# Hybrid state-space, convolution, attention and product-key expert network on one core

A Trainium2 kernel in Tile, and a series of changes to it. Each change is traced through the code, then its result is given.

The kernel runs a hybrid network over 16 meta columns and 256 sequence columns, held feature-major in `h`. Weights are packed in `wall` in the order of use; `load_to` brings them in by DMA, `_split` makes high and low F32R halves, and `wtile` hands them out one after another, so that `mm3` forms each product from three TensorE matmuls. `mixer` interleaves the remaining convolution and gate projections, listed in `rest`, with the steps of the generator `ssd`, and then normalises and gates `ys` in `gate`. PSUM banks come from the tags `mm`, `ax` and `acc`, and work that should follow the next products is queued in `self.later` and issued by `flush`. Tile derives all semaphores from the order in which the code reads and writes each tile, and reuses a slot of a tag once its earlier tile has been read for the last time.

## The inputs

The reference program's inputs, by name, type and shape:

~~~text
x: float32 [1, 256, 1024]
meta_tokens: float32 [16, 1024]
norm_mix_w: float32 [1, 1024]
w_in: float32 [1, 1024, 5136]
ssd_conv_w: float32 [1, 4, 2048]
ssd_conv_b: float32 [1, 2048]
ssd_dt_bias: float32 [1, 16]
ssd_A_log: float32 [1, 16]
ssd_D: float32 [1, 16]
ssd_norm_w: float32 [1, 1024]
conf_conv_w: float32 [1, 31, 1024]
conf_conv_b: float32 [1, 1024]
conf_ln_g: float32 [1, 1024]
conf_ln_b: float32 [1, 1024]
w_out: float32 [1, 2048, 1024]
norm_ffn_w: float32 [1, 1024]
peer_w_query: float32 [1, 1024, 2048]
peer_sub_keys_1: float32 [1, 8, 128, 128]
peer_sub_keys_2: float32 [1, 8, 128, 128]
peer_w_down: float32 [1, 16384, 1024]
peer_w_up: float32 [1, 16384, 1024]
norm_final_w: float32 [1024]
meta_tokens_2: float32 [16, 1024]
rel_bias_2: float32 [32, 16]
ln_ffn1_2: float32 [2, 1024]
ffn1_wi_2: float32 [2, 1024, 5632]
ffn1_wo_2: float32 [2, 2816, 1024]
ln_mix_2: float32 [2, 1024]
w_out_2: float32 [2, 1024, 1024]
ln_ffn2_2: float32 [2, 1024]
ffn2_wi_2: float32 [2, 1024, 5632]
ffn2_wo_2: float32 [2, 2816, 1024]
a_w_in_2: float32 [1, 1024, 3072]
a_qk_norm_2: float32 [1, 2, 64]
a_lambda_2: float32 [1, 4, 64]
a_subln_2: float32 [1, 128]
b_w_in_2: float32 [1, 1024, 584]
b_latent_norm_2: float32 [1, 2, 256]
b_w_uq_2: float32 [1, 256, 4608]
b_q_norm_2: float32 [1, 256]
b_w_uv_2: float32 [1, 16, 256, 64]
c_w_in_2: float32 [0, 1024, 1280]
c_qk_norm_2: float32 [0, 2, 64]
c_sinks_2: float32 [0, 16]
~~~

## The kernel

This version passes the check below. Parts that the changes do not touch are left out, as marked.

~~~python
from contextlib import ExitStack, contextmanager
import numpy as np
import concourse.bass as bass
import concourse.tile as tile
from concourse import mybir
F32 = mybir.dt.float32
F32R = mybir.dt.float32r
I32 = mybir.dt.int32
U32 = mybir.dt.uint32
AF = mybir.ActivationFunctionType
ALU = mybir.AluOpType
AX = mybir.AxisListType
PSUM = bass.MemoryType.PSUM
DRAM = bass.MemoryType.DRAM
P = 128
D = 1024
KD = D // P
S = 256
M = 16
T = M + S
DFF = 2816
KF = DFF // P
NEG = -1e30
GONE = -3e38
TPC = 8
HALF = 4
RB = 3
HB = 5
CUT = 3
LAST = 4
N1 = 4
NPOOL = 7
CONV_LATER = 1200
SHARE_A = 0.7
R0 = 271
PITCH = 320
AT = 64
NPAD = 64
OPAD = 80
QPAD = 112
EPAD = 112
GPADS = (336, 432, 400, 432)
RW = 400
VEC = {}
NVEC = 0
def _vec(name, n):
    global NVEC
    VEC[name] = (NVEC, n)
    NVEC += n
# ... lines 50 to 56 left out
def _tiles(w):
    k, m = w.shape
    return w.reshape(k // P, P, m // P, P).transpose(2, 0, 1, 3).reshape(-1, P, P)
def _tiles_cut(w, at):
    t = _tiles(w)
    kt = w.shape[0] // P
    a = t[: CUT * kt].reshape(CUT, kt, P, P)
    return np.concatenate([a[:, :at].reshape(-1, P, P), a[:, at:].reshape(-1, P, P), t[CUT * kt :]], 0)
def _cols(v):
    return np.ascontiguousarray(v.reshape(-1, P).T)
def weight_tiles(a):
    w_in = a["w_in"][0]
    z, xbc, dt, ca, cg = (w_in[:, 0:1024], w_in[:, 1024:3072], w_in[:, 3072:3088], w_in[:, 3088:4112], w_in[:, 4112:])
    out = []
    def pairs(x, y):
        n = x.shape[1] // P
        tx, ty = _tiles(x), _tiles(y)
        return np.stack([tx.reshape(n, -1, P, P), ty.reshape(n, -1, P, P)], 1).reshape(-1, P, P)
    cp = pairs(ca, cg)
    out.append(cp[: 16 * N1])
    out.append(_tiles(xbc))
    pad = np.zeros((D, P), np.float32)
    pad[:, :16] = dt
# ... lines 80 to 90 left out
    for l in range(2):
# ... lines 92 to 113 left out
        out.append(_tiles(a["ffn2_wo_2"][l]))
    n = sum(len(o) for o in out)
    if n % TPC:
        out.append(np.zeros((-n % TPC, P, P), np.float32))
    al = np.concatenate(out, 0)
    return np.ascontiguousarray(al.reshape(-1, TPC, P, P).transpose(0, 2, 1, 3)).reshape(-1, P, TPC * P)
def vectors(a):
    v = np.zeros((P, NVEC), np.float32)
    def put(name, x):
        o, n = VEC[name]
        v[: x.shape[0], o : o + n] = x
# ... lines 125 to 141 left out
    put("qk0", np.tile(a["a_qk_norm_2"][0, 0], 2)[:, None])
    put("qk1", np.tile(a["a_qk_norm_2"][0, 1], 2)[:, None])
# ... lines 144 to 162 left out
def buckets():
    rel = np.arange(RW) - R0
    n = np.abs(rel)
    large = np.full(RW, 8)
    for lo in (12, 16, 23, 32, 46, 64, 91):
        large += n >= lo
    b = np.where(rel > 0, 16, 0) + np.where(n < 8, n, large)
    return (np.arange(32)[:, None] == b[None, :]).astype(np.float32)
# ... lines 171 to 181 left out
class Net:
    def __init__(self, tc, ctx, I, out, dump=None):
# ... lines 184 to 186 left out
        self.per = ctx.enter_context(tc.tile_pool(name="per", bufs=1))
        self.wp = ctx.enter_context(tc.tile_pool(name="wp", bufs=1))
        self.tp = ctx.enter_context(tc.tile_pool(name="tp", bufs=1))
        self.dr = ctx.enter_context(tc.tile_pool(name="dr", bufs=1, space=DRAM))
        per = self.per
        self.vecs = per.tile([P, NVEC], F32, name="vecs")
        nc.sync.dma_start(out=self.vecs[:, :KD], in_=I["vecs"][:, :KD])
        self.cst = per.tile([P, 7 * P], F32, name="cst")
# ... lines 195 to 202 left out
        self.ones = per.tile([P, P], F32, name="ones")
        nc.vector.memset(self.ones, 1.0)
        self.eps = {}
        for e in (1e-5, 1e-6):
            t = per.tile([P, 1], F32, name="eps%d" % len(self.eps))
            nc.vector.memset(t, e)
            self.eps[e] = t
        warm = per.tile([P, 1], F32, name="warm")
        nc.scalar.activation(out=warm, in_=self.eps[1e-5], func=AF.Sqrt)
        self.h = per.tile([P, KD, T], F32, name="h")
        per.tile([P, 48], F32, name="upad")
        u = [per.tile([P, KD * PITCH], F32R, name=n) for n in ("uH", "uL")]
        per.tile([P, 80], F32, name="wpad")
# ... lines 216 to 228 left out
    def behind(self, eng):
        return self.tc.issue_after(next(i for i in reversed(self.nc.cur_bb.bb.instructions) if i.engine == eng.engine))
    def vec(self, name, i=0, n=1):
        o, _ = VEC[name]
        return self.vecs[:, o + i : o + i + n]
    def bank(self, tag="mm"):
        return self.ps.tile([P, 512], F32, name=tag, tag=tag, bufs=self.banks[tag])
    @contextmanager
    def psum(self, mm, ax, acc):
        with self.tc.tile_pool(name="ps", bufs=1, space=PSUM) as self.ps:
            self.banks = {"mm": mm, "ax": ax, "acc": acc}
            yield
    def t_(self, tag, bufs=2, n=T, dt=F32):
        return self.tp.tile([P, n], dt, name=tag, tag=tag, bufs=bufs)
    def _load(self, c):
        t = self.wp.tile([P, TPC, P], F32, name="raw", tag="raw", bufs=RB)
        self.nc.sync.dma_start(out=t.rearrange("p t m -> p (t m)"), in_=self.I["wall"][c])
        self.raw[c] = t
    def load_to(self, n):
        while self.loaded < min(n, self.nchunk):
            self._load(self.loaded)
            self.loaded += 1
    def _split(self, g):
        nc = self.nc
        w = self.raw[g // 2][:, (g % 2) * HALF : (g % 2) * HALF + HALF]
        H = self.wp.tile([P, HALF, P], F32R, name="wH", tag="wH", bufs=HB)
        L = self.wp.tile([P, HALF, P], F32R, name="wL", tag="wL", bufs=HB)
# ... lines 256 to 265 left out
    def wtile(self):
# ... lines 267 to 273 left out
        H, L = self.hl[g]
        return H[:, i], L[:, i]
    def mm3(self, ps, x, kt, a=0, b=None):
        mm = self.nc.tensor.matmul
        for k in range(a, kt if b is None else b):
            H, L = self.wtile()
            xH, xL = x(k)
            mm(ps, H, xH, start=(k == 0), stop=False)
            mm(ps, H, xL, start=False, stop=False)
            mm(ps, L, xH, start=False, stop=(k == kt - 1))
    def flush(self, all=False):
        todo, self.later = self.later, []
        for wait, f in todo:
            if wait and not all:
                self.later.append((wait - 1, f))
            else:
                f()
    def linear(self, mt, kt, x, n, evac, tags=("mm",)):
        for m in range(mt):
            ps = self.bank(tags[m % len(tags)])[:, :n]
            self.mm3(ps, x, kt)
            self.flush()
            evac(m, ps)
    def linear_cut(self, mt, kt, at, x, n, evac):
        ps = [self.bank()[:, :n] for _ in range(CUT)]
        for m in range(CUT):
            self.mm3(ps[m], x, kt, 0, at)
        for m in range(CUT):
            self.mm3(ps[m], x, kt, at, kt)
            evac(m, ps[m])
        self.linear(mt - CUT, kt, x, n, lambda m, p: evac(m + CUT, p))
    def pair(self, mt, kt, x, n, evac, second="mm"):
        for m in range(mt):
            a = self.bank()[:, :n]
            self.mm3(a, x, kt)
            b = self.bank(second)[:, :n]
            self.mm3(b, x, kt)
            self.flush()
            evac(m, a, b)
    def hilo(self, H, L, src, scale=1.0):
        nc = self.nc
        nc.scalar.activation(out=H, in_=src, func=AF.Copy, scale=scale)
        if isinstance(scale, float) and scale == 1.0:
            nc.vector.tensor_tensor(out=L, in0=src, in1=H.bitcast(F32), op=ALU.subtract)
        else:
            nc.vector.scalar_tensor_tensor(out=L, in0=src, scalar=scale, in1=H.bitcast(F32), op0=ALU.mult, op1=ALU.subtract)
    def root(self, out, src, scale, eps):
        self.nc.scalar.activation(out=out, in_=src, func=AF.Sqrt, scale=scale, bias=self.eps[eps][: src.shape[0]])
        self.nc.vector.reciprocal(out=out, in_=out)
    def head_sum(self, out, sel, sq, start, stop, wait=0):
        nc = self.nc
        n = sq.shape[-1]
        H, L = (self.bp.tile([P, n], F32R, name=t, bufs=2) for t in ("sqH", "sqL"))
        nc.scalar.activation(out=H, in_=sq, func=AF.Copy)
        nc.gpsimd.tensor_tensor(out=L, in0=sq, in1=H.bitcast(F32), op=ALU.subtract)
        def products():
            nc.tensor.matmul(out, sel, H, start=start, stop=False)
            nc.tensor.matmul(out, sel, L, start=False, stop=stop)
        self.later.append((wait, products))
    def u(self, a=0, b=T):
        if a == M and b == T:
            return lambda k: (self.vH[:, k], self.vL[:, k])
        return lambda k: (self.uH[:, k, a:b], self.uL[:, k, a:b])
    def norm_begin(self, wname, a=0, b=T):
        self.nw, self.na, self.nb = wname, a, b
        self.ssq = self.t_("ssq", 2)
    def norm_tile(self, d):
# ... lines 341 to 343 left out
        if d == 0:
            nc.scalar.activation(out=self.ssq[:, a:b], in_=src, func=AF.Square)
        else:
            sq = self.t_("sq", 3)
            nc.scalar.activation(out=sq[:, a:b], in_=src, func=AF.Square)
            nc.gpsimd.tensor_tensor(out=self.ssq[:, a:b], in0=self.ssq[:, a:b], in1=sq[:, a:b], op=ALU.add)
    def norm_end(self, eps, r=None):
        a, b = self.na, self.nb
        ps = self.bank("ax")[:, : b - a]
        self.nc.tensor.matmul(ps, self.ones, self.ssq[:, a:b], start=True, stop=True)
        if r is None:
            r = self.t_("rstd", 2)
        self.root(r[:, a:b], ps, 1.0 / D, eps)
        return r
    def bias_scratch(self, pool):
        nc = self.nc
        row = self.dr.tile([16, RW], F32, name="brow")
        self.bdram = self.dr.tile([P, 16 * RW], F32, name="bdram")
        hot = pool.tile([P, RW + 16], F32, name="hot", tag="xa", bufs=2)
        nc.scalar.dma_start(out=hot[:32], in_=self.I["hot"])
        yield
        ps = self.bank("ax")
        nc.tensor.matmul(ps[:16, :RW], hot[:32, RW:], hot[:32, :RW], start=True, stop=True)
        vb = pool.tile([16, RW], F32, name="vb")
        nc.scalar.activation(out=vb, in_=ps[:16, :RW], func=AF.Copy)
        nc.scalar.dma_start(out=row, in_=vb)
        nc.scalar.dma_start(out=self.bdram, in_=bass.AP(tensor=row.tensor, offset=row.offset, ap=[[0, P], [1, 16 * RW]]))
    def bias_load(self, pool):
        nc = self.nc
        def view(n, q0, k, hs=slice(0, 16)):
            off = R0 - q0 + hs.start * RW
            return bass.AP(tensor=self.bdram.tensor, offset=self.bdram.offset + off, ap=[[16 * RW - 1, n], [RW, hs.stop - hs.start], [1, k]])
        self.b1 = pool.tile([P, 16, 144], F32, name="b1")
        self.b2 = pool.tile([P, 16, T], F32, name="b2")
        self.b0 = pool.tile([M, 16, M], F32, name="b0")
        def piece(m):
            if m >= 8:
                return
            hs = slice(2 * m, 2 * m + 2)
            with self.behind(nc.sync):
                if m == 0:
                    nc.sync.dma_start(out=self.b0, in_=view(M, 0, M))
# ... lines 386 to 390 left out
    def mixer(self):
        nc = self.nc
        h = self.h
        with ExitStack() as ctx:
            self.share = 0.2
            self.norm_begin("norm_mix")
            for d in range(KD):
                self.norm_tile(d)
            pool = ctx.enter_context(self.tc.tile_pool(name="mx", bufs=1))
            cin = pool.tile([P, KD, 14 + T], F32, name="cin")
            nc.gpsimd.memset(cin[:, :, :14], 0.0)
            cy = pool.tile([P, KD, S], F32, name="cy")
            yH, yL = self.vH, self.vL
            xs = pool.tile([P, 16, T], F32, name="xs")
            sz = pool.tile([P, KD, S], F32, name="sz")
            NU = 2
            pool.tile([P, NPAD], F32, name="npad")
            nH = pool.tile([P, KD, PITCH], F32R, name="nH")[:, :, :T]
            nL = pool.tile([P, KD, PITCH], F32R, name="nL")[:, :, :T]
            un = lambda a=0, b=T: lambda k: (nH[:, k, a:b], nL[:, k, a:b])
            r = None
            def scaled():
                nonlocal r
                r = self.norm_end(1e-5)
                for d in range(KD):
                    t = self.t_("t", 2)
                    nc.vector.scalar_tensor_tensor(out=t, in0=h[:, d], scalar=self.vec("norm_mix", d), in1=r, op0=ALU.mult, op1=ALU.mult)
                    nc.scalar.activation(out=nH[:, d], in_=t, func=AF.Copy)
                    (nc.gpsimd if d % 2 else nc.vector).tensor_tensor(out=nL[:, d], in0=t, in1=nH[:, d].bitcast(F32), op=ALU.subtract)
            def conf0(m, a, b):
                if m == 0:
                    scaled()
                g = self.t_("g", 2)
                nc.vector.tensor_tensor(out=g, in0=b, in1=r, op=ALU.mult)
                nc.scalar.activation(out=g, in_=g, func=AF.Sigmoid)
                nc.vector.tensor_tensor(out=cin[:, m, 14:], in0=a, in1=r, op=ALU.mult)
                nc.gpsimd.tensor_tensor(out=cin[:, m, 14:], in0=cin[:, m, 14:], in1=g, op=ALU.mult)
            def conf(m, a, b):
                g = self.t_("g", 2)
                nc.scalar.activation(out=g, in_=b, func=AF.Sigmoid)
                nc.vector.tensor_tensor(out=cin[:, m, 14:], in0=a, in1=g, op=ALU.mult)
            NPE = 2
            cacc = {}
            def conv_pe(m):
                if m % 2 == 0:
                    cacc[m // 2] = self.bank("acc")
                ps = cacc[m // 2][:, m % 2 * S : m % 2 * S + S]
                for k in range(NPE):
                    dg = pool.tile([P, P], F32, name="dg", bufs=4)
                    nc.scalar.activation(out=dg, in_=self.ident, func=AF.Copy, scale=self.vec("cw_c", m * 31 + k))
                    nc.tensor.matmul(ps, dg, cin[:, m, k : k + S], start=(k == 0), stop=(k == NPE - 1))
            cp = {}
            def conv(ms):
                for k in range(NPE, 31):
                    for m in ms:
                        w = self.vec("cw_c", m * 31 + k)
                        src = cin[:, m, k : k + S]
                        acc = cacc[m // 2][:, m % 2 * S : m % 2 * S + S]
                        if k == NPE:
                            cp[m] = pool.tile([P, S], F32, name="cp", bufs=4)
                            nc.scalar.activation(out=cp[m], in_=src, func=AF.Identity, scale=w, bias=self.vec("cb_c", m))
                        elif k < NPE + NPOOL:
                            t2 = pool.tile([P, S], F32, name="t2", bufs=4)
                            nc.scalar.activation(out=t2, in_=src, func=AF.Copy, scale=w)
                            nc.gpsimd.tensor_tensor(out=cp[m], in0=cp[m], in1=t2, op=ALU.add)
                        else:
                            nc.vector.scalar_tensor_tensor(out=acc, in0=src, scalar=w, in1=acc, op0=ALU.mult, op1=ALU.add)
                for m in ms:
                    nc.vector.tensor_tensor(out=cy[:, m], in0=cacc[m // 2][:, m % 2 * S : m % 2 * S + S], in1=cp[m], op=ALU.add)
            def xbc(m, ps):
                acc = pool.tile([P, RW + 16], F32, name="xa", bufs=2)[:, :T]
                nc.scalar.activation(out=acc, in_=ps, func=AF.Identity, scale=self.vec("cw_x", 4 * m + 3), bias=self.vec("cb_x", m))
                for k in range(3):
                    n = 3 - k
                    nc.vector.scalar_tensor_tensor(out=acc[:, n:], in0=ps[:, : T - n], scalar=self.vec("cw_x", 4 * m + k), in1=acc[:, n:], op0=ALU.mult, op1=ALU.add)
                nc.scalar.activation(out=xs[:, m], in_=acc, func=AF.Silu)
            self.pair(NU, KD, self.u(), T, conf0)
            def conf1(m):
                self.pair(1, KD, un(), T, lambda _, a, b: conf(m, a, b))
                conv_pe(m)
            for m in range(NU):
                conv_pe(m)
            for m in range(NU, N1):
                conf1(m)
            with self.tc.high_priority(-CONV_LATER):
                for m in range(0, N1, 2):
                    conv((m, m + 1))
            self.share = SHARE_A
            self.linear(16, KD, un(), T, xbc)
            bs = self.bias_scratch(pool)
            next(bs)
            dt = pool.tile([16, T], F32, name="dt")
            dta = pool.tile([16, T], F32, name="dta")
            def dtf(m, ps):
                ab = pool.tile([16, T], F32, name="dab")
                nc.vector.tensor_scalar(out=dt, in0=ps[:16], scalar1=self.vec("dtb")[:16], scalar2=None, op0=ALU.add)
                nc.vector.scalar_tensor_tensor(out=ab, in0=dt, scalar=-1.0, in1=dt, op0=ALU.mult, op1=ALU.max)
                nc.scalar.activation(out=ab, in_=ab, func=AF.Exp, scale=-1.0)
                nc.scalar.activation(out=ab, in_=ab, func=AF.Ln, bias=1.0)
                nc.vector.scalar_tensor_tensor(out=dt, in0=dt, scalar=0.0, in1=ab, op0=ALU.max, op1=ALU.add)
                an = pool.tile([P, RW + 16], F32, name="an", tag="xa", bufs=2)[:16, :1]
                nc.scalar.activation(out=an, in_=self.vec("alog")[:16], func=AF.Exp)
                nc.vector.tensor_scalar(out=dta, in0=dt, scalar1=an, scalar2=-1.0, op0=ALU.mult, op1=ALU.mult)
            self.linear(1, KD, un(), T, dtf)
            def zf(m, ps):
                nc.scalar.activation(out=sz[:, m], in_=ps, func=AF.Copy)
            def z2(c):
                self.linear(2, KD, un(M, T), S, lambda m, ps: zf(m + 2 * c, ps))
            ys = pool.tile([P, KD, S], F32, name="ys")
            def gate(q):
                ds = range(4 * q, 4 * q + 4)
                for d in ds:
                    nc.vector.scalar_tensor_tensor(out=ys[:, d], in0=xs[:, d, M:], scalar=self.vec("ssd_D", d), in1=ys[:, d], op0=ALU.mult, op1=ALU.add)
                    nc.scalar.activation(out=sz[:, d], in_=sz[:, d], func=AF.Silu)
                    nc.gpsimd.tensor_tensor(out=ys[:, d], in0=ys[:, d], in1=sz[:, d], op=ALU.mult)
                ps = self.bank("ax")[:2, :S]
                for d in ds:
                    sq = self.t_("sq", 3)[:, :S]
                    nc.scalar.activation(out=sq, in_=ys[:, d], func=AF.Square)
                    i = d // 2 - 2 * q
                    nc.tensor.matmul(ps, self.band1[:, 15 - i : 17 - i], sq, start=(d == ds[0]), stop=(d == ds[-1]))
                rg = pool.tile([P, S], F32, name="rg", bufs=1)
                nc.gpsimd.memset(rg, 0.0)
                self.root(rg[:2], ps, 1.0 / 256, 1e-5)
                ps = self.bank("ax")
                for i in range(2):
                    nc.tensor.matmul(ps[:, i * S : i * S + S], self.ident[:, i : i + 1].to_broadcast([P, P]), rg, start=True, stop=True)
                for d in ds:
                    i = d // 2 - 2 * q
                    nc.vector.scalar_tensor_tensor(out=ys[:, d], in0=ys[:, d], scalar=self.vec("ssd_nw", d), in1=ps[:, i * S : i * S + S], op0=ALU.mult, op1=ALU.mult)
                    self.hilo(yH[:, d], yL[:, d], ys[:, d])
            with self.tc.tile_pool(name="sd", bufs=1) as sp:
                sd = self.ssd(sp, xs, dt, dta, ys)
                rest = [(conf1, m) for m in range(N1, 8)] + [(z2, c) for c in range(4)]
                for c, n in enumerate((2, 2, 1, 1, 0, 1, 1)):
                    next(sd, None)
                    if c == 3:
                        next(bs, None)
                    if c == 5:
                        gate(0)
                    for f, m in [rest.pop(0) for _ in range(n)]:
                        f(m)
                        if f is conf1 and m % 2:
                            with self.tc.high_priority(-CONV_LATER):
                                conv((m - 1, m))
                for _ in sd:
                    pass
                gate(1)
            pool = ctx.enter_context(self.tc.tile_pool(name="my", bufs=1))
            pool.tile([P, 112], F32, name="cpad")
            cH = pool.tile([P, KD, S], F32R, name="cH")
            cL = pool.tile([P, KD, S], F32R, name="cL")
            def layer_norm():
                mean = pool.tile([P, S], F32, name="mean")
                ps = self.bank("ax")[:, :S]
                for d in range(KD):
                    nc.tensor.matmul(ps, self.ones, cy[:, d], start=(d == 0), stop=(d == KD - 1))
                nc.scalar.activation(out=mean, in_=ps, func=AF.Copy, scale=1.0 / D)
                ps = self.bank("ax")[:, :S]
                for d in range(KD):
                    nc.vector.tensor_tensor(out=cy[:, d], in0=cy[:, d], in1=mean, op=ALU.subtract)
                    sq = self.t_("sq", 3)[:, :S]
                    nc.scalar.activation(out=sq, in_=cy[:, d], func=AF.Square)
                    nc.tensor.matmul(ps, self.ones, sq, start=(d == 0), stop=(d == KD - 1))
                rs = pool.tile([P, S], F32, name="rs")
                self.root(rs, ps, 1.0 / D, 1e-5)
                for d in range(KD):
                    t = self.t_("t", 2)[:, :S]
                    nc.vector.tensor_tensor(out=t, in0=cy[:, d], in1=rs, op=ALU.mult)
                    nc.scalar.activation(out=cy[:, d], in_=t, func=AF.Silu, scale=self.vec("ln_g", d), bias=self.vec("ln_b", d))
                    self.hilo(cH[:, d], cL[:, d], cy[:, d])
            self.dump("ys", ys)
            layer_norm()
            def add(m, ps):
                nc.vector.tensor_tensor(out=h[:, m, M:], in0=ps, in1=h[:, m, M:], op=ALU.add)
            self.linear_cut(8, KD, 4, lambda k: (yH[:, k], yL[:, k]), S, add)
            self.norm_begin("norm_ffn", M, T)
            def add2(m, ps):
                add(m, ps)
                self.norm_tile(m)
            self.linear(8, KD, lambda k: (cH[:, k], cL[:, k]), S, add2)
            self.dump("hA", h)
    def ssd(self, pool, xs, dt, dta, ys):
        nc = self.nc
        prev = pool.tile([P, 16, 64], F32, name="prev")
        span = ((0, M), (M, P), (M + P, P))
        V = {}
        def prep(c):
# ... lines 579 to 583 left out
            tk = pool.tile([P, 2, 16], F32, name="tk", bufs=3)
# ... lines 585 to 589 left out
            acs = pool.tile([P, 16], F32, name="acs", bufs=3)
            nc.vector.tensor_copy(out=acs[:L], in_=ps[:L, :16])
            wst = None
            if c < 2:
                wst = pool.tile([P, 16], F32, name="wst", bufs=2)
# ... lines 595 to 597 left out
            if c < 2:
# ... lines 599 to 601 left out
                bt = pool.tile([P, 4, P], F32, name="bt", bufs=2)
                nc.scalar.activation(out=bt[:L].rearrange("p g n -> p (g n)"), in_=ps[:L], func=AF.Copy)
            if c:
# ... lines 605 to 607 left out
                cb = pool.tile([P, 4, P], F32, name="cb", bufs=2)
                nc.vector.tensor_tensor(out=cb, in0=ps.rearrange("p (g l) -> p g l", l=P), in1=self.tri[:, None, :].to_broadcast([P, 4, P]), op=ALU.mult)
            V[c] = tk, acs, wst, bt, cb
        def front(c, q):
# ... lines 612 to 620 left out
            if c:
                xdt = pool.tile([P, 8, 64], F32, name="xdt", bufs=2)
                nc.vector.tensor_tensor(out=xdt, in0=v, in1=tk[:, 1, hs, None].to_broadcast([P, 8, 64]), op=ALU.mult)
            if c < 2:
                xst = pool.tile([P, 8, 64], F32, name="xst", bufs=2)
                nc.vector.tensor_tensor(out=xst[:L], in0=v, in1=wst[:L, hs, None].to_broadcast([L, 8, 64]), op=ALU.mult)
            if c:
                A = pool.tile([P, 8, P], F32, name="A", bufs=2)
                Mt = pool.tile([P, 8, P], F32, name="Mt", bufs=2)
# ... lines 630 to 639 left out
                if c < 2:
                    cd = pool.tile([P, 8], F32, name="cd", bufs=2)
# ... lines 642 to 651 left out
        def outp(c, q):
# ... lines 653 to 655 left out
            for i in range(4):
                for e in range(2):
# ... lines 658 to 660 left out
                    nc.tensor.matmul(o, prev[:, 8 * q + hh], A[:, hh], start=False, stop=True)
            nc.scalar.activation(out=ys[:, 4 * q : 4 * q + 4, a - M : a - M + L], in_=ps.rearrange("p (i l) -> p i l", l=P), func=AF.Copy)
        def state(c, q):
            L = span[c][1]
# ... lines 665 to 698 left out
    def peer(self):
        nc = self.nc
        h = self.h
        NT = P
        with ExitStack() as ctx:
            pool = ctx.enter_context(self.tc.tile_pool(name="pr", bufs=1))
            buf = pool.tile([P, NT, S], F32, name="buf")
            hd_ = self.dr.tile([P, KD, S], F32, name="hd")
# ... lines 707 to 715 left out
            def carve(*shape):
                nonlocal at
                n = int(np.prod(shape))
                v = small[:, at : at + n]
                at += n
                if len(shape) == 1:
                    return v
                names = "abcd"[: len(shape)]
                return v.rearrange("p (%s) -> p %s" % (" ".join(names), " ".join(names)), **{c: k for c, k in zip(names[1:], shape[1:])})
# ... lines 725 to 732 left out
                def scores():
                    p2 = self.bank("ax")
                    for tt in range(2):
                        nc.tensor.matmul(p2[:, tt * P : (tt + 1) * P], q[:, tt * P : (tt + 1) * P], keys[:, m // 2, m % 2], start=True, stop=True)
                    nc.scalar.activation(out=sc[:, :, m], in_=p2[:, :S].rearrange("p (t k) -> p t k", k=P), func=AF.Copy)
# ... lines 738 to 754 left out
            def top16(val, idx, src):
                nc.vector.max(out=val[:, :8], in_=src)
                nc.vector.max_index(out=idx[:, :8], in_max=val[:, :8], in_values=src)
                nc.vector.match_replace(out=src, in_to_replace=val[:, :8], in_values=src, imm_value=GONE)
                nc.vector.max(out=val[:, 8:], in_=src)
                nc.vector.max_index(out=idx[:, 8:], in_max=val[:, 8:], in_values=src)
# ... lines 761 to 839 left out
            def value(r, ps):
                n = 4 * done
                if n < S:
                    nc.scalar.activation(out=buf[:, r, n:], in_=ps[:, n:], func=AF.Gelu)
                if n:
                    t = self.t_("t", 2)
                    nc.scalar.activation(out=t[:, :n], in_=ps[:, :n], func=AF.Gelu)
                    (nc.gpsimd if r % 2 else nc.vector).tensor_tensor(out=buf[:, r, :n], in0=t[:, :n], in1=buf[:, r, :n], op=ALU.mult)
            self.share = 0.5
            for r_ in range(NT):
                self.linear(1, KD, self.u(M), S, lambda m, ps: value(r_, ps))
                pace += 1.5
                while pace >= 1:
                    pace -= 1
                    while work:
                        try:
                            next(work[0])
                            break
                        except StopIteration:
                            work.pop(0)
                if r_ >= 60:
                    assert not work
                    if pend >= 0 and done < S // 4:
                        gates(pend, r_ + 1)
                        done += 1
# ... lines 865 to 867 left out
            assert done == S // 4, done
            self.share = 0.0
            y = [self.bank("acc") for _ in range(4)]
            N0 = NT - LAST
            def act(r):
                i = r % LAST if r < N0 else LAST + r - N0
                t = self.uH[:, i, AT:], self.uL[:, i, AT:]
                self.hilo(*t, buf[:, r])
                acts[r] = t
            def add(r, d):
                H, L = self.wtile()
                o = y[d // 2][:, (d % 2) * S : (d % 2 + 1) * S]
                aH, aL = acts[r]
                for i, (a, b) in enumerate(((H, aH), (H, aL), (L, aH))):
                    nc.tensor.matmul(o, a, b, start=(r == 0 and d % 2 == 0 and i == 0), stop=(r == NT - 1 and i == 2), skip_group_check=True)
                return o
            acts = {}
            act(0)
            act(1)
            for r in range(N0):
                if r + 2 < N0:
                    act(r + 2)
                if N0 - 3 * LAST <= r < N0 and (N0 - r) % 3 == 0:
                    act(NT - (N0 - r) // 3)
                for d in range(KD):
                    add(r, d)
                if r == 4:
                    nc.scalar.dma_start(out=h[:, :, M:], in_=hd_)
                    nc.scalar.dma_start(out=h[:, :, :M], in_=self.I["mt2"])
                    w2 = pool.tile([P, KD], F32, name="w2")
# ... lines 898 to 903 left out
            def u(d):
                self.hilo(self.uH[:, d, M:T], self.uL[:, d, M:T], h[:, d, M:], w2[:, d : d + 1])
            for d in range(KD):
# ... lines 907 to 910 left out
                if d < LAST:
                    u(d)
                for t, scale in ((q[0], 1.0), (q[1], self.vec("norm_fin", d))):
                    sq = self.t_("sq", 3)[:, :S] if d else t
                    nc.scalar.activation(out=sq, in_=o, func=AF.Square, scale=scale)
                    if d:
                        nc.gpsimd.tensor_tensor(out=t, in0=t, in1=sq, op=ALU.add)
# ... lines 918 to 920 left out
            def factor():
# ... lines 922 to 930 left out
                nc.vector.tensor_tensor(out=rn[:, M:], in0=t, in1=r, op=ALU.mult)
                with self.tc.high_priority(-600):
                    for d in range(KD):
                        nc.vector.scalar_tensor_tensor(out=h[:, d, M:], in0=h[:, d, M:], scalar=self.vec("norm_fin", d), in1=r, op0=ALU.mult, op1=ALU.mult)
# ... lines 935 to 937 left out
    def ffn(self, nxt, final=False, lo=0, each=None, pad=GPADS[0]):
        nc = self.nc
        with self.tc.tile_pool(name="ff", bufs=1) as pool:
            n = T - lo
            w = 512 if n > S else S
            pool.tile([P, pad], F32, name="gpad")
            gH = pool.tile([P, KF, w], F32R, name="gH")[:, :, :n]
            gL = pool.tile([P, KF, w], F32R, name="gL")[:, :, :n]
            r = None
            def act(m, a, b):
                nonlocal r
                if r is None:
                    r = (self.factor or (lambda: self.norm_end(1e-6)))()[:, lo:]
                    self.factor = None
                s = self.t_("g", 2, n)
# ... lines 953 to 963 left out
            def add(m, ps):
                nc.vector.scalar_tensor_tensor(out=self.h[:, m, lo:], in0=ps, scalar=0.5, in1=self.h[:, m, lo:], op0=ALU.mult, op1=ALU.add)
                if nxt:
                    self.norm_tile(m)
                if final:
                    nc.sync.dma_start(out=self.out[:, m], in_=self.h[:, m, M:])
            self.linear(8, KF, lambda k: (gH[:, k], gL[:, k]), n, add)
    def proj_out(self, oH, oL, nxt, lo=0):
        self.norm_begin(nxt, lo)
        def add(m, ps):
            self.nc.vector.tensor_tensor(out=self.h[:, m, lo:], in0=ps, in1=self.h[:, m, lo:], op=ALU.add)
            self.norm_tile(m)
        self.linear_cut(8, KD, 6, lambda k: (oH[:, k], oL[:, k]), T - lo, add)
    QT = ((0, M, M), (M, P, 144), (144, P, T))
    PIECES = ((0, 72), (72, 72), (144, P))
    def pieces(self, n):
        return [p for p in self.PIECES if p[0] < n]
    def token_root(self, pool, ps, nh, scale, mul):
        nc = self.nc
        ss = pool.tile([16, T], F32, name="ss", bufs=1)
        nc.vector.tensor_copy(out=ss[:nh], in_=ps)
        p2 = self.bank("ax")
        for g, (a, n, _) in enumerate(self.QT):
            nc.tensor.transpose(p2[:n, g * nh : (g + 1) * nh], ss[:nh, a : a + n], self.ident[:nh, :nh])
        rq = pool.tile([P, 3, nh], F32, name="rq", bufs=2)
        f = rq.rearrange("p g h -> p (g h)")
        nc.vector.memset(f, 1.0)
        nc.scalar.activation(out=f[:M, :nh], in_=p2[:M, :nh], func=AF.Sqrt, scale=scale, bias=self.eps[1e-6][:M])
        nc.scalar.activation(out=f[:, nh:], in_=p2[:, nh : 3 * nh], func=AF.Sqrt, scale=scale, bias=self.eps[1e-6])
        nc.vector.reciprocal(out=f, in_=f)
        nc.vector.tensor_scalar(out=f, in0=f, scalar1=mul, scalar2=None, op0=ALU.mult)
        return rq
    def attn_a(self, nxt):
        nc = self.nc
        with ExitStack() as ctx:
            pool = ctx.enter_context(self.tc.tile_pool(name="aa", bufs=1))
            lm = pool.tile([P, 4], F32, name="lm")
# ... lines 1001 to 1007 left out
            nlam = pool.tile([P, 1], F32, name="nlam")
            nc.vector.tensor_tensor(out=nlam, in0=lm[:, 3:4], in1=lm[:, 2:3], op=ALU.subtract)
            nc.vector.tensor_scalar(out=nlam, in0=nlam, scalar1=-(0.8 - 0.6), scalar2=None, op0=ALU.add)
            w01 = pool.tile([P, 2], F32, name="w01")
            nc.vector.tensor_scalar(out=w01, in0=self.halfm, scalar1=self.vec("qk0"), scalar2=self.vec("qk1"), op0=ALU.mult, op1=ALU.mult)
            wsub = pool.tile([P, 1], F32, name="wsub")
            nc.vector.tensor_scalar(out=wsub, in0=self.vec("subln"), scalar1=0.8, scalar2=None, op0=ALU.mult)
            kz = pool.tile([P, 8, 2, T], F32, name="kz")
            qq = pool.tile([P, 8, T], F32, name="qq")
            vt = pool.tile([P, 3, 8, P], F32, name="vt")
            r = None
            pk = self.bank("acc")[:16, :T]
            def kf(m, ps):
                nonlocal r
                if r is None:
                    r = self.norm_end(1e-6)
                nc.vector.tensor_tensor(out=kz[:, m, 0], in0=ps, in1=r, op=ALU.mult)
                sq = self.t_("sq", 3)
                nc.scalar.activation(out=sq, in_=kz[:, m, 0], func=AF.Square)
                self.head_sum(pk, self.bands[:, 1, 14 - 2 * m : 30 - 2 * m], sq, m == 0, m == 7, 0)
            self.linear(8, KD, self.u(), T, kf)
            rk = pool.tile([P, T], F32, name="rk")
            nc.gpsimd.memset(rk, 0.0)
            self.later.append((0, lambda: self.root(rk[:16], pk, 1.0 / 64, 1e-6)))
            def kscale(m):
                p2 = self.bank("ax")[:, :T]
                for i in range(2):
                    nc.tensor.matmul(p2[64 * i : 64 * i + 64], self.ident[:, 2 * m + i : 2 * m + i + 1].to_broadcast([P, 64]), rk, start=True, stop=True)
                for i in (1, 0):
                    nc.vector.scalar_tensor_tensor(out=kz[:, m, i], in0=kz[:, m, 0], scalar=w01[:, i : i + 1], in1=p2, op0=ALU.mult, op1=ALU.mult)
            pq = self.bank("acc")[:16, :T]
            def qf(m, ps):
                if m:
                    kscale(m - 1)
                nc.vector.tensor_tensor(out=qq[:, m], in0=ps, in1=r, op=ALU.mult)
                sq = self.t_("sq", 3)
                nc.scalar.activation(out=sq, in_=qq[:, m], func=AF.Square)
                self.head_sum(pq, self.bands[:, 1, 14 - 2 * m : 30 - 2 * m], sq, m == 0, m == 7, 0)
            self.linear(8, KD, self.u(), T, qf)
            def vf(m, ps):
                t = self.t_("g", 2)
                nc.vector.tensor_tensor(out=t, in0=ps, in1=r, op=ALU.mult)
                p2 = self.bank("ax")
                for i, (ka, kn) in enumerate(self.PIECES):
                    nc.tensor.transpose(p2[:kn, i * P : (i + 1) * P], t[:, ka : ka + kn], self.ident)
                nc.scalar.activation(out=vt[:72, 0:2, m], in_=p2[:72, :256].rearrange("p (i e) -> p i e", e=P), func=AF.Copy)
                nc.scalar.activation(out=vt[:, 2, m], in_=p2[:, 256:384], func=AF.Copy)
            self.linear(1, KD, self.u(), T, lambda m, ps: vf(0, ps))
            kscale(7)
            rq = self.token_root(pool, pq, 16, 1.0 / 64, 0.125)
            pool.tile([P, OPAD], F32, name="opad")
            oH = pool.tile([P, 8, PITCH], F32R, name="oH")[:, :, :T]
            oL = pool.tile([P, 8, PITCH], F32R, name="oL")[:, :, :T]
            def tail(items):
                on = [pool.tile([P, 4, P], F32, name="on", bufs=4) for _ in items]
                so = pool.tile([P, 3, 4], F32, name="so", bufs=2)
                nc.vector.memset(so, 1.0)
                v = [po[g].rearrange("p (h e) -> p h e", e=P)[: self.QT[g][1], h0 % 4 : h0 % 4 + nh] for g, h0, nh in items]
                for i, (g, h0, nh) in enumerate(items):
                    n = self.QT[g][1]
                    nc.scalar.activation(out=on[i][:n, :nh], in_=v[i], func=AF.Square)
                    nc.vector.tensor_reduce(out=so[:n, i, :nh], in_=on[i][:n, :nh], axis=AX.X, op=ALU.add)
                self.root(so, so, 1.0 / P, 1e-6)
                for i, (g, h0, nh) in enumerate(items):
                    a, n, _ = self.QT[g]
                    nc.vector.tensor_tensor(out=on[i][:n, :nh], in0=v[i], in1=so[:n, i, :nh, None].to_broadcast([n, nh, P]), op=ALU.mult)
                    p2 = self.bank("ax")
                    for k in range(nh):
                        nc.tensor.transpose(p2[:, k * P : k * P + n], on[i][:n, k], self.ident[:n, :n])
                    hs = slice(h0, h0 + nh)
                    self.hilo(oH[:, hs, a : a + n], oL[:, hs, a : a + n], p2.rearrange("p (h t) -> p h t", t=P)[:, :nh, :n], wsub)
            def meta(h0):
                po[0] = self.bank()
                for i in range(4):
                    nc.tensor.matmul(po[0][:M, i * P : (i + 1) * P], pt0[:, h0 + i], vt[:M, 0, h0 + i], start=True, stop=True)
            po = {}
            def logits(g, hd):
                a, n, nk = self.QT[g]
                bt = self.b1 if g == 1 else self.b2
                lg = pool.tile([P, 2, T], F32, name="lg", bufs=4)
# ... lines 1088 to 1092 left out
            def attend(g, hd, lg):
                a, n, nk = self.QT[g]
                pcs = self.pieces(nk)
                if hd % 4 == 0:
                    po[g] = self.bank("acc")
                st = pool.tile([P, 2, 2], F32, name="st", bufs=4)
# ... lines 1099 to 1105 left out
                p2 = self.bank("ax")
                for i, (ka, kn) in enumerate(pcs):
                    nc.tensor.transpose(p2[:kn, i * P : i * P + n], lg[:, 0, ka : ka + kn], self.ident)
                pt = pool.tile([P, 3, P], F32, name="pt", bufs=2)
# ... lines 1110 to 1112 left out
                o = po[g][:, (hd % 4) * P : (hd % 4 + 1) * P]
                for i, (ka, kn) in enumerate(pcs):
                    nc.tensor.matmul(o, pt[:kn, i], vt[:kn, i, hd], start=(i == 0), stop=(i == len(pcs) - 1))
            for hd in range(8):
# ... lines 1117 to 1133 left out
    def meta_p(self, pool, qq, kz, rq, nlam):
# ... lines 1135 to 1140 left out
        lg = pool.tile([M, 16, M], F32, name="lg0")
        st = pool.tile([M, 2, 16], F32, name="st0")
# ... lines 1143 to 1159 left out
        pt = pool.tile([M, 8, M], F32, name="pt0")
        nc.scalar.activation(out=pt.rearrange("p h k -> p (h k)"), in_=p2[:M, :128], func=AF.Copy)
        return pt
    def attn_b(self, nxt):
        nc = self.nc
        with ExitStack() as ctx:
            pool = ctx.enter_context(self.tc.tile_pool(name="ab", bufs=1))
            uv = pool.tile([P, 2048], F32, name="uv")
            nc.scalar.dma_start(out=uv, in_=self.I["uv"])
            ckv = pool.tile([P, 2, T], F32, name="ckv")
            cq = pool.tile([P, 2, T], F32, name="cq")
            pool.tile([P, QPAD], F32, name="qpad")
            qH = pool.tile([P, 2, PITCH], F32R, name="qH")[:, :, :T]
            qL = pool.tile([P, 2, PITCH], F32R, name="qL")[:, :, :T]
            kix = pool.tile([P, 2, T], F32, name="kix")
            wix = pool.tile([8, T], F32, name="wix")
            qi = pool.tile([P, 4, T], F32, name="qi")
            vt = pool.tile([P, 3, 1024], F32, name="vt")
            pool.tile([P, EPAD], F32, name="epad")
            oH = pool.tile([P, 8, S], F32R, name="oH")
            oL = pool.tile([P, 8, S], F32R, name="oL")
# ... lines 1181 to 1220 left out
            wt = pool.tile([P, 2, 8], F32, name="wt")
# ... lines 1222 to 1226 left out
            def qif(m, ps):
                nc.scalar.activation(out=qi[:, m], in_=ps, func=AF.Copy)
# ... lines 1229 to 1231 left out
            for g in (1, 2):
                a, n, nk = self.QT[g]
                sc = pool.tile([P, T], F32, name="sc", bufs=1)
# ... lines 1235 to 1244 left out
                wk = pool.tile([P, T], F32, name="wk", bufs=2)
                m8 = pool.tile([P, 8], F32, name="m8", bufs=2)
# ... lines 1247 to 1260 left out
            def query(hd):
                if hd % 8 == 0:
                    pqs[hd // 8] = self.bank("acc")[:8, :T]
                t = pool.tile([P, 2, T], F32, name="qa", bufs=10 + QS)
                qa[hd] = t
                sqs = []
                def qaf(m, ps):
                    nc.scalar.activation(out=t[:, m], in_=ps, func=AF.Copy, scale=self.vec("q_norm", m))
                    sq = self.t_("sq", 3)
                    nc.scalar.activation(out=sq, in_=ps, func=AF.Square)
                    sqs.append(sq)
# ... lines 1272 to 1275 left out
            QS = 2
# ... lines 1277 to 1284 left out
            def logits(g, hh, rq):
# ... lines 1286 to 1290 left out
                lg = pool.tile([P, T], F32, name="lg", bufs=4)
                nc.vector.scalar_tensor_tensor(out=lg[:, :nk], in0=ps[:, :nk], scalar=rq[:, g, hh % 8 : hh % 8 + 1], in1=bt[:, hh, :nk], op0=ALU.mult, op1=ALU.add)
                return lg
            def attend(g, hh, lg, po):
# ... lines 1295 to 1297 left out
                st = pool.tile([P, 2], F32, name="st", bufs=6)
# ... lines 1299 to 1305 left out
                pt = pool.tile([P, 3, P], F32, name="pt", bufs=3)
# ... lines 1307 to 1335 left out
    def second(self):
        self.share = 0.0
        with self.tc.tile_pool(name="bp", bufs=1) as bp:
            self.bp = bp
            self.bands = bp.tile([P, 2, 32], F32R, name="bands")
# ... lines 1341 to 1356 left out
def first_weights():
    return 8 * 16 + 16 * 8 + 8 + 64 + 64 + 64 + 128 + 2 * 1024
def build(tc, I, out, dump=None, start=None, stop=None):
    with ExitStack() as ctx:
# ... lines 1361 to 1369 left out
        if start == "C":
            with net.psum(4, 2, 2), tc.tile_pool(name="bs", bufs=1) as bs:
# ... lines 1372 to 1389 left out
def kernel(**inputs):
# ... lines 1391 to 1395 left out
    for name, a in data.items():
        arrays[f"in_{name}_dram"] = a
        aps[name] = nc.dram_tensor(f"in_{name}_dram", a.shape, mybir.dt.from_np(a.dtype), kind="ExternalInput").ap()
    out = nc.dram_tensor("out_0_dram", (P, KD, S), F32, kind="ExternalOutput").ap()
# ... lines 1400 to 1405 left out
~~~

## The check

Each version is built for the chip and then run in the instruction-level simulator with its race detector on. The run must end, and the outputs must be finite and agree with the reference within bounds. A version can fail by a data race (a PSUM bank conflict among them), a semaphore race, a deadlock, NaN or inf, wrong values, a read of memory that it has not written, or a refusal by the build. The simulator fills memory that was never written with NaN and refuses most reads of bytes that still belong to an earlier tile. Tile gives a tile its slot at its first write; tiles of one tag take their slots in the order in which the code first writes them, while other ready work may be reordered; a deadlock over slots is found when the kernel is built.

## Change 1, to the kernel above

~~~diff
--- before.py
+++ after.py
@@ -38,8 +38,8 @@
 NPAD = 64
 OPAD = 80
 QPAD = 112
-EPAD = 112
-GPADS = (336, 432, 400, 432)
+EPAD = 80
+GPADS = (368, 496, 368, 496)
 RW = 400
 VEC = {}
 NVEC = 0
@@ -467,16 +467,17 @@
             self.pair(NU, KD, self.u(), T, conf0)
             def conf1(m):
                 self.pair(1, KD, un(), T, lambda _, a, b: conf(m, a, b))
-                conv_pe(m)
+                self.later.append((0, lambda: conv_pe(m)))
             for m in range(NU):
-                conv_pe(m)
+                self.later.append((0, lambda m=m: conv_pe(m)))
             for m in range(NU, N1):
                 conf1(m)
+            self.share = SHARE_A
+            self.linear(1, KD, un(), T, xbc)
             with self.tc.high_priority(-CONV_LATER):
                 for m in range(0, N1, 2):
                     conv((m, m + 1))
-            self.share = SHARE_A
-            self.linear(16, KD, un(), T, xbc)
+            self.linear(15, KD, un(), T, lambda m, ps: xbc(m + 1, ps))
             bs = self.bias_scratch(pool)
             next(bs)
             dt = pool.tile([16, T], F32, name="dt")
@@ -499,19 +500,22 @@
             ys = pool.tile([P, KD, S], F32, name="ys")
             def gate(q):
                 ds = range(4 * q, 4 * q + 4)
+                sqs = []
                 for d in ds:
                     nc.vector.scalar_tensor_tensor(out=ys[:, d], in0=xs[:, d, M:], scalar=self.vec("ssd_D", d), in1=ys[:, d], op0=ALU.mult, op1=ALU.add)
                     nc.scalar.activation(out=sz[:, d], in_=sz[:, d], func=AF.Silu)
                     nc.gpsimd.tensor_tensor(out=ys[:, d], in0=ys[:, d], in1=sz[:, d], op=ALU.mult)
+                    sqs.append(pool.tile([P, S], F32, name="t2", bufs=4))
+                    nc.scalar.activation(out=sqs[-1], in_=ys[:, d], func=AF.Square)
+                yield
                 ps = self.bank("ax")[:2, :S]
-                for d in ds:
-                    sq = self.t_("sq", 3)[:, :S]
-                    nc.scalar.activation(out=sq, in_=ys[:, d], func=AF.Square)
+                for d, sq in zip(ds, sqs):
                     i = d // 2 - 2 * q
                     nc.tensor.matmul(ps, self.band1[:, 15 - i : 17 - i], sq, start=(d == ds[0]), stop=(d == ds[-1]))
                 rg = pool.tile([P, S], F32, name="rg", bufs=1)
                 nc.gpsimd.memset(rg, 0.0)
                 self.root(rg[:2], ps, 1.0 / 256, 1e-5)
+                yield
                 ps = self.bank("ax")
                 for i in range(2):
                     nc.tensor.matmul(ps[:, i * S : i * S + S], self.ident[:, i : i + 1].to_broadcast([P, P]), rg, start=True, stop=True)
@@ -522,22 +526,36 @@
             with self.tc.tile_pool(name="sd", bufs=1) as sp:
                 sd = self.ssd(sp, xs, dt, dta, ys)
                 rest = [(conf1, m) for m in range(N1, 8)] + [(z2, c) for c in range(4)]
-                for c, n in enumerate((2, 2, 1, 1, 0, 1, 1)):
+                gs = [gate(0), gate(1)]
+                due = []
+                def run(n):
+                    for f, m in [rest.pop(0) for _ in range(n)]:
+                        f(m)
+                        for ms in due:
+                            with self.tc.high_priority(-CONV_LATER):
+                                conv(ms)
+                        due.clear()
+                        if f is conf1 and m % 2:
+                            due.append((m - 1, m))
+                run(1)
+                for c, n in enumerate((1, 2, 1, 1, 0, 1)):
                     next(sd, None)
                     if c == 3:
                         next(bs, None)
                     if c == 5:
-                        gate(0)
-                    for f, m in [rest.pop(0) for _ in range(n)]:
-                        f(m)
-                        if f is conf1 and m % 2:
-                            with self.tc.high_priority(-CONV_LATER):
-                                conv((m - 1, m))
+                        next(gs[0])
+                    run(n)
+                next(sd, None)
+                next(gs[0])
+                run(len(rest))
                 for _ in sd:
                     pass
-                gate(1)
+                next(gs[1])
+                next(gs[0], None)
+                next(gs[1])
+                next(gs[1], None)
             pool = ctx.enter_context(self.tc.tile_pool(name="my", bufs=1))
-            pool.tile([P, 112], F32, name="cpad")
+            pool.tile([P, 64], F32, name="cpad")
             cH = pool.tile([P, KD, S], F32R, name="cH")
             cL = pool.tile([P, KD, S], F32R, name="cL")
             def layer_norm():
~~~

The change resizes pads, defers `conv_pe` through `self.later`, emits `conv` later, and turns `gate` into a generator stepped between calls of `run` and `sd`. Two things are to be checked: whether both `conv_pe` calls of a pair are flushed before `conv` uses their `cacc` bank, and whether the `t2` tiles shared by `conv` and `gate` get slots in an order that can always proceed.

`flush` runs in `linear` and `pair` after the products and before `evac`. `conv_pe(0)` and `conv_pe(1)` are flushed in the pair of `conf1(2)`, `conv_pe(2)` in that of `conf1(3)`, and `conv_pe(3)` in `self.linear(1, KD, un(), T, xbc)`, ahead of `conv((0, 1))` and `conv((2, 3))`. Later `conv_pe(5)` is flushed inside `conf1(6)`, and only then does `run` issue `conv((4, 5))`; `conv_pe(7)` is flushed inside `z2(0)`, ahead of `conv((6, 7))`. Every `cacc` bank has both halves first.

A `conv` call takes 12 `t2` tiles, six taps for two `m`, and all 48 are requested when `run` returns at `c == 2`; none waits on `gate`. `gs[0]` takes four at `c == 5`, and its second step issues the matmuls that free them before `gs[1]` takes four. The single `rg` is read in `gs[0]`'s third step, ahead of `gs[1]`'s second.

The counts 1 + 6 + 1 use all eight entries of `rest`, so `sz` is complete before `gs[1]` starts, and three `next` calls finish each generator.

Verdict: it passes the check.

Result: the version passed the check.

## Change 2, on top of change 1

~~~diff
--- before.py
+++ after.py
@@ -547,7 +547,6 @@
                     run(n)
                 next(sd, None)
                 next(gs[0])
-                run(len(rest))
                 for _ in sd:
                     pass
                 next(gs[1])
~~~

The change removes the call `run(len(rest))` that stood between the second step of `gs[0]` and the loop that drains `sd`. Two things are to be checked: whether every slice of `sz` that `gs[1]` reads has been written by `zf`, and whether the tiles that `wtile` hands to the later projections are the ones packed for them in `wall`.

`rest` has eight entries: `conf1` for `m` 4 to 7, then `z2` for `c` 0 to 3. `run(1)` pops one and the loop's counts 1, 2, 1, 1, 0, 1 pop six, which makes seven. The eighth, `(z2, 3)`, was popped by the deleted call in the version it starts from. `zf(m + 2 * c, ps)` writes slices 6 and 7 of `sz` only for `c` = 3, so these two are never written.

`next(gs[1])` runs the first loop of `gate(1)` over `d` 4 to 7. Slices 4 and 5 come from `z2(2)` at `c == 5`. At `d` = 6, `nc.scalar.activation(out=sz[:, d], in_=sz[:, d], func=AF.Silu)` reads a slice with no writer; on a chip it would gate `ys` with leftover bytes.

The weights are a second fault. `wtile` takes no index and hands out tiles in packed order, so the 2 × 8 tiles of `z2(3)` go to the following `linear_cut`. That by itself gives wrong numbers, seen when outputs are compared, whereas the read of `sz` is refused during the run.

Verdict: it reads memory that it has not written, or goes out of bounds.

Result: the version read memory that it had not written, or went out of bounds.

~~~text
RuntimeError: Attempt to read data for sbuf tensor sz_143 (id: 29) accessed memory that's uninitialized
~~~

## Change 3, to the kernel above

~~~diff
--- before.py
+++ after.py
@@ -38,8 +38,8 @@
 NPAD = 64
 OPAD = 80
 QPAD = 112
-EPAD = 112
-GPADS = (336, 432, 400, 432)
+EPAD = 80
+GPADS = (368, 496, 368, 496)
 RW = 400
 VEC = {}
 NVEC = 0
@@ -522,7 +522,19 @@
             with self.tc.tile_pool(name="sd", bufs=1) as sp:
                 sd = self.ssd(sp, xs, dt, dta, ys)
                 rest = [(conf1, m) for m in range(N1, 8)] + [(z2, c) for c in range(4)]
-                for c, n in enumerate((2, 2, 1, 1, 0, 1, 1)):
+                gs = [gate(0), gate(1)]
+                due = []
+                def run(n):
+                    for f, m in [rest.pop(0) for _ in range(n)]:
+                        f(m)
+                        for ms in due:
+                            with self.tc.high_priority(-CONV_LATER):
+                                conv(ms)
+                        due.clear()
+                        if f is conf1 and m % 2:
+                            due.append((m - 1, m))
+                run(1)
+                for c, n in enumerate((1, 2, 1, 1, 0, 1)):
                     next(sd, None)
                     if c == 3:
                         next(bs, None)
@@ -537,7 +549,7 @@
                     pass
                 gate(1)
             pool = ctx.enter_context(self.tc.tile_pool(name="my", bufs=1))
-            pool.tile([P, 112], F32, name="cpad")
+            pool.tile([P, 64], F32, name="cpad")
             cH = pool.tile([P, KD, S], F32R, name="cH")
             cL = pool.tile([P, KD, S], F32R, name="cL")
             def layer_norm():
~~~

The change resizes pads, adds the list `gs`, the list `due` and the function `run`, calls `run(1)` before the loop over `sd`, and shortens the loop's tuple of counts. Two things are to be checked: whether `rest` is used up before `gate(1)` reads `sz`, and whether `ys` and `sz` are written before any instruction issued by `gs = [gate(0), gate(1)]` reads them.

`run(1)` pops one of the eight entries of `rest`, and the loop, whose body still pops for itself, takes 1 + 2 + 1 + 1 + 0 + 1 = 6. The entry `(z2, 3)` stays, so `zf` never fills `sz[:, 6]` and `sz[:, 7]` before the final `gate(1)`, and its 16 weight tiles go to the next projection. This is one fault, but a read that comes earlier breaks first.

`gate` holds no `yield`, so it is a plain function, and `gs = [gate(0), gate(1)]` issues both bodies on the spot. At that line `sd` is a generator that has not been stepped, so `ys` has no writer, and no `z2` has been called, so `sz` has none either.

The vector instruction that reads `ys[:, 0]` also takes `xs[:, 0, M:]` and must wait for the products and activations of `xbc(0)`. `nc.scalar.activation(out=sz[:, d], in_=sz[:, d], func=AF.Silu)` has no producer to wait for. It reads `sz[:, 0]` before anything has been written there.

Verdict: it reads memory that it has not written, or goes out of bounds.

Result: the version read memory that it had not written, or went out of bounds.

~~~text
RuntimeError: Attempt to read data for sbuf tensor sz_143 (id: 29) accessed memory that's uninitialized
~~~
